# A change to a kernel

A Trainium2 kernel in Tile. Each change is traced through the code before it is run; then its result is given, and at the end why.

## The inputs

From the reference program:

~~~python
D_MODEL = 1024
BATCH = 1
SEQ = 256
DEPTH = 1
EPS = 1e-6
POOL_WINDOWS = (2, 4, 8, 16)
N_POOL_GROUPS = len(POOL_WINDOWS)
POOL_WIDTH = D_MODEL // 2
POOL_GC = POOL_WIDTH // N_POOL_GROUPS
HEAD_DIM = 64
N_Q_HEADS = (D_MODEL // 2) // HEAD_DIM
N_KV_HEADS = 2
GROUP = N_Q_HEADS // N_KV_HEADS
ATTN_WIDTH = N_Q_HEADS * HEAD_DIM
KV_WIDTH = N_KV_HEADS * HEAD_DIM
WINDOW = 128
BLOCK = 128
NEG_INF = -1e30
ROPE_THETA = 500000.0
ROT_DIM = HEAD_DIM // 4
N_BRANCHES = 2
GATE_WIDTH = N_BRANCHES * D_MODEL
IN_SPLITS = (POOL_WIDTH, POOL_WIDTH + ATTN_WIDTH, POOL_WIDTH + ATTN_WIDTH + KV_WIDTH,
             POOL_WIDTH + ATTN_WIDTH + 2 * KV_WIDTH)
IN_WIDTH = POOL_WIDTH + ATTN_WIDTH + 2 * KV_WIDTH + GATE_WIDTH
D_FF = 4 * D_MODEL
DEPTH_2 = 2
GRID_W = 64
CTX_LEN = 256
N_MIXERS = 3
FFN_HIDDEN = -(-8 * D_MODEL // (3 * 256)) * 256
CONV_WIDTH = 3
MLA_HEADS = D_MODEL // 64
MLA_Q_LORA = 3 * D_MODEL // 4
MLA_KV_LORA = D_MODEL // 4
MLA_NOPE = 64
MLA_ROPE = 32
def setup_inputs(seed=0):
    out = dict(first_inputs(seed))
    for name, value in second_inputs(seed + 1).items():
        if name != "x":
            out[name + "_2"] = value
    return out
def setup_inputs(seed=0):
    import zlib
    import numpy as np
    out = dict(_drawn_inputs(seed))
    spreads = {}
    factors = {'b_in': 3.151,
     'attn_sinks': 4.764,
     'ctx_2': 24.871,
     'norm_mix_g_2': 6.808,
     'norm_ffn_g_2': 64.0,
     'conv_b_2': 64.0,
     'mla_q_norm_g_2': 64.0,
     'mla_w_q_up_2': 10.459,
     'mla_kv_norm_g_2': 64.0,
     'mla_qn_nope_g_2': 64.0,
     'mla_qn_rope_g_2': 64.0,
     'mla_kn_nope_g_2': 64.0,
     'mla_kn_rope_g_2': 64.0,
     'c_ctx_2': 3.572,
     'mla_w_in_2': 2.849,
     'mla_w_kv_up_2': 2.822,
     'mla_w_out_2': 2.831}
    for name, (base, spread) in spreads.items():
        noise = np.random.default_rng([zlib.crc32(name.encode()), seed]).standard_normal(out[name].shape)
        drawn = base * np.exp(spread * noise) if base else spread * noise
        out[name] = jnp.asarray(drawn.astype(out[name].dtype))
    for name, factor in factors.items():
        out[name] = (out[name] * factor).astype(out[name].dtype)
    return out
~~~

## The kernel

This version passes the check below. Parts that the changes do not touch are left out, as marked.

~~~python
import math
from contextlib import ExitStack
import numpy as np
import concourse.bass as bass
import concourse.tile as tile
from concourse import mybir
from concourse._compat import with_exitstack
from concourse.masks import make_identity
F32 = mybir.dt.float32
F32R = mybir.dt.float32r
BF16 = mybir.dt.bfloat16
AF = mybir.ActivationFunctionType
ALU = mybir.AluOpType
AX = mybir.AxisListType
D = 1024
KC = 8
T = 256
EPS = 1e-6
FF = 2816
FC = FF // 128
NEG = -1e30
def _groups(total, step):
    return [(i, min(step, total - i)) for i in range(0, total, step)]
class Weight:
    def __init__(self, name, w, cw, nk):
        K, M = w.shape
        kcs = _groups(K // 128, nk)
        self.name, self.cw, self.nk = name, cw, K // 128
        self.tiles = []
# ... lines 30 to 41 left out
    def __init__(self):
        self.cols, self.n, self.at = [], 0, {}
    def add(self, name, a):
        a = a.reshape(128, -1)
        self.at[name] = (self.n, a.shape[1])
        self.cols.append(a)
        self.n += a.shape[1]
    def vec(self, name, v):
        self.add(name, v.reshape(-1, 128).T)
    def row(self, name, v):
        v = v.reshape(1, -1)
        self.add(name, np.broadcast_to(v, (128, v.shape[1])))
    def array(self):
        return np.ascontiguousarray(np.concatenate(self.cols, axis=1))
def _interleave(a, b, n):
    K = a.shape[0]
    return np.stack([a.reshape(K, -1, n), b.reshape(K, -1, n)], axis=2).reshape(K, -1)
def _layout(inp):
    f32 = np.float32
    W = {}
    def weight(name, w, cw=256, nk=4):
        W[name] = Weight(name, w, cw, nk)
# ... lines 64 to 116 left out
    col = np.tile(np.arange(64, dtype=f32), 4)
# ... lines 118 to 127 left out
    def tok(a):
        return np.ascontiguousarray(a[0].T.reshape(KC, 128, T).transpose(1, 0, 2).reshape(128, KC * T))
# ... lines 130 to 134 left out
def body(ctx: ExitStack, tc, W, pack, pack1, small_d, small1_d, mod_d, cs_d, x_d, ctx_d, out_d):
    nc = tc.nc
    PSUM = bass.MemoryType.PSUM
    const = ctx.enter_context(tc.tile_pool(name="const", bufs=1))
    wp = ctx.enter_context(tc.tile_pool(name="wp", bufs=4))
    xp = ctx.enter_context(tc.tile_pool(name="xp", bufs=9))
    sp = ctx.enter_context(tc.tile_pool(name="sp", bufs=2))
    tiny = ctx.enter_context(tc.tile_pool(name="tiny", bufs=3))
    mm = ctx.enter_context(tc.tile_pool(name="mm", bufs=6, space=PSUM))
    ms = ctx.enter_context(tc.tile_pool(name="ms", bufs=2, space=PSUM))
    nm = [0]
    pin = tc.keep_in_program_order
    def name(s):
        nm[0] += 1
        return f"{s}_{nm[0]}"
    def bank():
        return mm.tile([128, 512], F32, tag="mm", name=name("mm"))
    def misc():
        return ms.tile([128, 512], F32, tag="ms", name=name("ms"))
    def scratch(n=512, tag="s", bufs=3):
        return sp.tile([128, n], F32, tag=tag, name=name(tag), bufs=bufs)
    def small(n, tag="t"):
        return tiny.tile([128, n], F32, tag=tag, name=name(tag))
    warm = const.tile([128, 1], F32, name="warm")
    nc.vector.memset(warm, 0.0)
    nc.scalar.copy(warm, warm)
    sm = const.tile([128, pack.n], F32, name="sm")
    h = const.tile([128, KC, 2 * T], F32, name="h")
    xv = x_d.rearrange("p (c t) -> p c t", c=KC)
    g1 = pack.at["g_mix_pre"][0] + KC
    nc.scalar.dma_start(out=sm[:, 0:g1], in_=small_d[:, 0:g1])
    for i in range(4):
        nc.sync.dma_start(out=h[:, 2 * i : 2 * i + 2, 0:T], in_=xv[:, 2 * i : 2 * i + 2, :])
    b1p = tc.tile_pool(name="b1p", bufs=1)
    modp = tc.tile_pool(name="modp", bufs=1)
    mp = modp.__enter__()
    b1 = b1p.__enter__()
    sm1 = b1.tile([128, pack1.n], F32, name="sm1")
    def cst(n, i=None, cnt=1):
        t, p = (sm, pack) if n in pack.at else (sm1, pack1)
        o, k = p.at[n]
        return t[:, o : o + k] if i is None else t[:, o + i : o + i + cnt]
    ident = const.tile([128, 128], F32, name="ident")
    make_identity(nc, ident)
    ident32 = const.tile([128, 128], F32, name="ident32")
    nc.vector.tensor_scalar(out=ident32, in0=ident, scalar1=32.0, scalar2=None, op0=ALU.mult)
    ones = const.tile([128, 128], F32, name="ones")
    nc.vector.memset(ones, 1.0)
    onesr = const.tile([128, 128], F32R, name="onesr")
    nc.vector.tensor_copy(onesr, ones)
    mhalf = const.tile([128, 16], F32, name="mhalf")
    nc.vector.memset(mhalf, -0.5)
    def split(hi, lo, src):
        nc.scalar.copy(hi, src)
        nc.vector.tensor_tensor(out=lo, in0=src, in1=hi.bitcast(F32), op=ALU.subtract)
    def load(w, g, i=None):
        out = []
        for off, n, cols in W[w].tiles[g] if i is None else [W[w].tiles[g][i]]:
            sz = n * cols
            raw = wp.tile([128, sz], F32, tag="wr", name=name("wr"), bufs=3)
            nc.sync.dma_start(out=raw, in_=W[w].ap[off : off + 128 * sz].rearrange("(p c) -> p c", p=128))
            hi = wp.tile([128, sz], F32R, tag="wh", name=name("wh"))
            lo = wp.tile([128, sz], F32R, tag="wl", name=name("wl"))
            split(hi, lo, raw)
            hv, lv = (t.rearrange("p (k c) -> p k c", k=n) for t in (hi, lo))
            out += [(hv[:, k, :], lv[:, k, :]) for k in range(n)]
        return out
    def acc(o, pairs, start, stop):
        for i, (a, b) in enumerate(pairs):
            nc.tensor.matmul(o, a, b, start=start and i == 0, stop=stop and i == len(pairs) - 1, skip_group_check=True)
    def feat(ks, X, outs, seen=None):
        seen = set() if seen is None else seen
        for k in range(len(ks)):
            feat_k(ks, k, X, outs, seen)
    def feat_k(ks, k, X, outs, seen):
        (wh, wl), (xh, xl) = ks[k], X[k]
        for m, (o, b) in enumerate(outs):
            c = slice(m * 128, (m + 1) * 128)
            acc(o, ((wh[:, c], xh), (wh[:, c], xl), (wl[:, c], xh)), b not in seen, k == len(ks) - 1)
            seen.add(b)
    def toks(ks, X, outs):
        seen = set()
        for k, (wh, wl) in enumerate(ks):
            xh, xl = X[k]
            for o, b, t0 in outs:
                s = slice(t0, t0 + 128)
                acc(o, ((xh[:, s], wh), (xl[:, s], wh), (xh[:, s], wl)), b not in seen, k == len(ks) - 1)
                seen.add(b)
    def feat2(w, g, X):
        b = bank()
        feat(load(w, g), X, [(b[:, 0:T], 0), (b[:, T : 2 * T], 0)])
        return b
    def chunks(pool, tag, n):
        res = []
        for i in range((n + 1) // 2):
            t = pool.tile([128, 2, 2 * T], F32R, tag=tag, name=name(tag))
            res += [(t[:, 0, j * T : (j + 1) * T], t[:, 1, j * T : (j + 1) * T]) for j in range(2)]
        return res[:n]
    class Stats:
        def __init__(self, n=KC // 2):
            self.bank, self.n, self.i = misc(), n, 0
        def add(self, p):
            sq = scratch()
            nc.scalar.activation(sq.rearrange("p (c t) -> p c t", c=2), p, AF.Square)
            last = self.i == self.n - 1
            if last:
                parts = [(ones, sq)]
            else:
                hi = sp.tile([128, 512], F32R, tag="sqh", name=name("sqh"))
                lo = sp.tile([128, 512], F32R, tag="sql", name=name("sql"))
                split(hi, lo, sq)
                parts = [(onesr, hi), (onesr, lo)]
            for j in range(2):
                acc(self.bank[:, 0:T], [(o, x[:, j * T : (j + 1) * T]) for o, x in parts],
                    self.i == 0 and j == 0, last and j == 1)
            self.i += 1
        def done(self):
            var, r = small(2, "var"), small(2, "r")
            for t in range(2):
                nc.vector.scalar_tensor_tensor(out=scratch(T, "y")[:, 0:128], in0=self.bank[:, t * 128 : (t + 1) * 128],
                                               scalar=EPS * D, in1=ident, op0=ALU.add, op1=ALU.mult,
                                               accum_out=var[:, t : t + 1])
            nc.gpsimd.tensor_tensor(out=r, in0=var, in1=mhalf[:, 0:2], op=ALU.pow)
            rb = misc()
            for t in range(2):
                nc.tensor.matmul(rb[:, t * 128 : (t + 1) * 128], r[:, t : t + 1].to_broadcast([128, 128]), ident32,
                                 start=t == 0, stop=True, skip_group_check=True)
            return rb[:, 0:T], r
    def pair(s, i):
        return h[:, 2 * i : 2 * i + 2, s * T : (s + 1) * T]
    def norm(s, st, dst, gain, shift):
        rb, _ = st.done()
        for c in range(KC):
            y = scratch(T, "y")
            nc.vector.scalar_tensor_tensor(out=y, in0=h[:, c, s * T : (s + 1) * T], scalar=gain(c), in1=rb,
                                           op0=ALU.mult, op1=ALU.mult)
            hi, lo = dst[c]
            nc.scalar.activation(hi, y, AF.Identity, bias=shift(c))
            nc.vector.scalar_tensor_tensor(out=lo, in0=y, scalar=shift(c), in1=hi.bitcast(F32),
                                           op0=ALU.add, op1=ALU.subtract)
    def post(src, st, gain, then):
        rb, _ = st.done()
        for c in range(KC):
            y = scratch(T, "y")
            nc.vector.scalar_tensor_tensor(out=y, in0=src[:, c, :], scalar=gain(c), in1=rb, op0=ALU.mult, op1=ALU.mult)
            (nc.gpsimd if c % 2 else nc.vector).tensor_tensor(out=lat(c), in0=lat(c), in1=y, op=ALU.add)
            then(c)
    def gained(X, c, gain):
        hi, lo = X[c]
        nc.scalar.activation(hi, lat(c), AF.Copy, scale=gain(c))
        nc.vector.scalar_tensor_tensor(out=lo, in0=lat(c), scalar=gain(c), in1=hi.bitcast(F32),
                                       op0=ALU.mult, op1=ALU.subtract)
    def lat(c):
        return h[:, c, 0:T]
    def con(c):
        return h[:, c, T : 2 * T]
    def full(pool, tag, n):
        res = []
        for i in range(n):
            t = pool.tile([128, 2, 2 * T], F32R, tag=tag, name=name(tag))
            res.append((t[:, 0, :], t[:, 1, :]))
        return res
    def half(X, s):
        return [(a[:, s * T : (s + 1) * T], b[:, s * T : (s + 1) * T]) for a, b in X]
    def wide(w, g, X):
        b = [bank(), bank()]
        feat(load(w, g), X, [(b[0], 0), (b[1], 1)])
        return b
    def by_stream(w, gs, X, order):
        ks = [load(w, g) for g in gs]
        bs = [[bank(), bank()] for g in gs]
        seen = [set() for g in gs]
        for s in order:
            xs = half(X, s)
            if s == order[0]:
                for k in range(len(xs)):
                    for i in range(len(gs)):
                        feat_k(ks[i], k, xs, [(b[:, s * T : (s + 1) * T], m) for m, b in enumerate(bs[i])], seen[i])
            else:
                for i in range(len(gs)):
                    feat(ks[i], xs, [(b[:, s * T : (s + 1) * T], m) for m, b in enumerate(bs[i])], seen[i])
            yield s, bs
    def residual(b, c, l, g, s):
        v = (lat, con)[s](c)
        nc.vector.scalar_tensor_tensor(out=v, in0=b, scalar=mod(l, s, g)(c), in1=v, op0=ALU.mult, op1=ALU.add)
    mods = [[const.tile([128, 48], F32, name=f"mod{l}{s}") for s in range(2)] for l in range(2)]
    cs = mp.tile([128, 2 * D], F32, name="cs")
    def mod_steps(l, g, streams):
        for c in range(KC):
            raw = mp.tile([128, D], F32, tag="mr", name=name("mr"), bufs=2)
            o = (8 * g + c) * 128
            nc.sync.dma_start(out=raw, in_=mod_d[l][o : o + 128, :])
            for s in streams:
                junk = mp.tile([128, D], BF16, tag="mj", name=name("mj"))
# ... lines 329 to 340 left out
    def background():
        for s in (1, 0):
            for g in range(2):
                yield from mod_steps(0, g, (s,))
        for g in range(2, 6):
            yield from mod_steps(0, g, (0, 1))
        for g in range(6):
            yield from mod_steps(1, g, (0, 1) if g < 2 else (0,))
    bg = background()
    made = set()
    def tick(n=1):
        for _ in range(n):
            next(bg, None)
    def finish(*what):
        while not made.issuperset(what):
            tick()
    def mod(l, s, g):
        return lambda c: mods[l][s][:, 8 * g + c : 8 * g + c + 1]
    def vec(n):
        return lambda c: cst(n, c)
    mix = b1.tile([128, KC, T], F32, name="mix")
    rs = b1.tile([128, T], F32, name="rs")
    rs2 = rs.unsqueeze(1).to_broadcast([128, 2, T])
    with tc.tile_pool(name="at", bufs=1) as at:
        X = chunks(xp, "x", KC)
# ... lines 366 to 371 left out
        qkv = at.tile([128, 2, 768], F32, name="qkv")
        st = Stats()
        for g in (2, 0, 1):
            b = bank()
            toks(first if g == 2 else load("w_in", 2 + g), X, [(b[:, 0:T], 0, 0), (b[:, T : 2 * T], 0, 128)])
            if g == 2:
# ... lines 378 to 381 left out
                rt = b1.tile([128, 2], F32, name="rt")
# ... lines 383 to 393 left out
        rp = at.tile([128, 4, 2, 10, 8], F32, name="rp", tag="difs")
        rope = [rp[:, i] for i in range(4)]
# ... lines 396 to 399 left out
        kd = at.tile([128, 2, 2, 2, 64], F32, name="kd")
# ... lines 401 to 403 left out
        u = at.tile([128, 4, T], F32, name="u", tag="PT0")
# ... lines 405 to 410 left out
        sums = at.tile([128, 2, 4, T], F32, name="sums", tag="sums")
        difs = at.tile([128, 4, T], F32, name="difs", tag="difs")
        cur = u
        for g in range(4):
# ... lines 415 to 418 left out
            d = difs[:, g, :]
            nc.gpsimd.tensor_scalar(out=d, in0=nxt[:, g, :], scalar1=0.5 / w, scalar2=None, op0=ALU.mult)
            nc.gpsimd.tensor_tensor(out=d[:, 0:16], in0=nxt[:, g, 0:16], in1=cst("icnt", 16 * g, 16), op=ALU.mult)
            nc.gpsimd.tensor_tensor(out=d, in0=d, in1=u[:, g, :], op=ALU.subtract)
            cur = nxt
        qT = at.tile([128, 4, T], F32, name="qT")
        kT = at.tile([128, 2, T], F32, name="kT")
        for i in (2, 0, 1):
            b = bank()
            for j in range(2):
                for t in range(2):
                    src = qkv[:, t, (2 * i + j) * 128 : (2 * i + j + 1) * 128] if i < 2 else kd[:, t, j]
                    if i == 2:
                        src = src.rearrange("p a d -> p (a d)")
                    nc.tensor.transpose(b[:, (2 * j + t) * 128 : (2 * j + t + 1) * 128], src, ident)
            dst = qT[:, 2 * i : 2 * i + 2, :] if i < 2 else kT
            nc.scalar.copy(dst.rearrange("p j t -> p (j t)"), b)
        nc.sync.dma_start(out=cs, in_=cs_d)
        nc.sync.dma_start(out=h[:, :, T : 2 * T], in_=ctx_d.rearrange("p (c t) -> p c t", c=KC))
        gates = at.tile([128, 16, T], F32, name="gates")
        def gate(g):
            b = feat2("w_in", 5 + g, X)
            nc.vector.tensor_tensor(out=gates[:, 2 * g : 2 * g + 2, :], in0=b.rearrange("p (c t) -> p c t", c=2),
                                    in1=rs2, op=ALU.mult)
        S = [at.tile([128, 8, 128], F32, name="S0"), at.tile([128, 8, 256], F32, name="S1", tag="sums")]
        def scores(qb):
            nk = 128 * (qb + 1)
            per = 512 // nk
            for h0 in range(0, 8, per):
                b = bank()
                bv = b.rearrange("p (h k) -> p h k", h=per)
                for j in range(per):
                    pr = (h0 + j) % 4
                    r = slice(64 * ((h0 + j) // 4), 64 * ((h0 + j) // 4) + 64)
                    nc.tensor.matmul(bv[:, j, :], qT[r, pr, qb * 128 : qb * 128 + 128], kT[r, pr // 2, 0:nk],
                                     start=True, stop=True)
                m = cst("mask", 256 - nk, nk).unsqueeze(1).to_broadcast([128, per, nk])
                nc.vector.scalar_tensor_tensor(out=S[qb][:, h0 : h0 + per, :], in0=bv, scalar=0.125, in1=m,
                                               op0=ALU.mult, op1=ALU.add)
        def softmax(qb):
            nk = 128 * (qb + 1)
            mx, den, es = small(8, "mx"), small(8, "den"), small(8, "es")
            nc.vector.tensor_reduce(out=mx, in_=S[qb], axis=AX.X, op=ALU.max)
            nc.vector.tensor_tensor(out=mx, in0=mx, in1=cst("sinks"), op=ALU.max)
            nc.vector.tensor_tensor(out=es, in0=cst("sinks"), in1=mx, op=ALU.subtract)
# ... lines 464 to 473 left out
        PT = [at.tile([128, 8, 1, 128], F32, name="PT0", tag="PT0"), at.tile([128, 8, 2, 128], F32, name="PT1")]
        def weigh(qb):
            nk = 128 * (qb + 1)
            per = 512 // nk
            for h0 in range(0, 8, per):
                b = bank()
                for j in range(4):
                    hd, kb = h0 + j // (qb + 1), j % (qb + 1)
                    nc.tensor.transpose(b[:, j * 128 : (j + 1) * 128], S[qb][:, hd, kb * 128 : kb * 128 + 128], ident)
                nc.scalar.copy(PT[qb][:, h0 : h0 + per].rearrange("p h b q -> p (h b q)"), b)
# ... lines 484 to 495 left out
        YA = chunks(xp, "x", 4)
# ... lines 497 to 514 left out
        DX = chunks(xp, "x", 4)
        for g in range(4):
            split(DX[g][0], DX[g][1], difs[:, g, :])
        (wh, wl), = load("w_pool", 0)
        YP = chunks(xp, "x", 4)
# ... lines 520 to 529 left out
        M = chunks(xp, "x", KC)
# ... lines 531 to 549 left out
    with tc.tile_pool(name="hid", bufs=12) as hid:
        X = chunks(xp, "x", KC)
        st1 = Stats()
        def then(c):
            gained(X, c, vec("g_mlp_pre"))
            if c % 2:
                st1.add(pair(0, c // 2))
        post(mix, st, vec("g_mix_post"), then)
        rb, _ = st1.done()
        nc.vector.tensor_copy(rs, rb)
        def mlp_up(b):
            r = scratch()
            nc.vector.scalar_tensor_tensor(out=r.rearrange("p (c t) -> p c t", c=2),
                                           in0=b.rearrange("p (c t) -> p c t", c=2), scalar=0.0, in1=rs2,
                                           op0=ALU.max, op1=ALU.mult)
            nc.scalar.activation(r, r, AF.Square)
            t = hid.tile([128, 2, 2 * T], F32R, tag="x", name=name("hid"))
            split(t[:, 0, :], t[:, 1, :], r)
            return [(t[:, 0, j * T : (j + 1) * T], t[:, 1, j * T : (j + 1) * T]) for j in range(2)]
        for i in range(2):
            H = []
# ... lines 571 to 581 left out
            if i == 1:
                finish((0, 1, 0), (0, 1, 1))
                X = full(xp, "x", KC)
# ... lines 585 to 604 left out
    with tc.tile_pool(name="hid2", bufs=14) as hid:
        norm(0, st1, half(X, 0), mod(0, 0, 1), mod(0, 0, 0))
        M = full(hid, "x", KC)
        def conv(c, bc, bu):
            z = hid.tile([128, 512], F32, tag="z", name=name("z"), bufs=2)
            nc.scalar.copy(z, bc)
            nc.vector.tensor_tensor(out=z, in0=bu, in1=z, op=ALU.mult)
            y = scratch()
            zv, yv = (a.rearrange("p (s t) -> p s t", s=2) for a in (z, y))
            nc.scalar.activation(y, z, AF.Identity, scale=cst("ck1", c), bias=cst("cb", c))
            nc.vector.scalar_tensor_tensor(out=yv[:, :, 1:T], in0=zv[:, :, 0 : T - 1], scalar=cst("ck0", c),
                                           in1=yv[:, :, 1:T], op0=ALU.mult, op1=ALU.add)
            nc.vector.scalar_tensor_tensor(out=yv[:, :, 0 : T - 1], in0=zv[:, :, 1:T], scalar=cst("ck2", c),
                                           in1=yv[:, :, 0 : T - 1], op0=ALU.mult, op1=ALU.add)
            return y
# ... lines 620 to 635 left out
        sts = [Stats(), None]
        def settle(b, i, l, g, s, st):
            for j in range(2):
                residual(b[j][:, s * T : (s + 1) * T], 2 * i + j, l, g, s)
            st.add(pair(s, i))
# ... lines 641 to 648 left out
        X = full(xp, "x", KC)
        for s, bs in by_stream("conv_out", (2, 3), M, (0, 1)):
            if s == 1:
                sts[1] = Stats()
                for g in range(2):
                    sts[1].add(pair(1, g))
            for i in range(2):
                settle(bs[i], 2 + i, 0, 2, s, sts[s])
            norm(s, sts[s], half(X, s), mod(0, s, 4), mod(0, s, 3))
        def swiglu(bg_, bu):
            s = scratch()
            nc.scalar.activation(s, bg_, AF.Silu)
            nc.vector.tensor_tensor(out=s, in0=bu, in1=s, op=ALU.mult)
            hh, = full(hid, "x", 1)
            split(hh[0], hh[1], s)
            return hh
        for i in range(2):
            H = []
            f0 = 0
            if i == 0:
                f0 = 2
                for s, bs in by_stream("ffn_in0", (0, 1), X, (0, 1)):
                    pass
                H = [swiglu(*b) for b in bs]
            for f in range(f0, FC // 2):
                H.append(swiglu(*wide("ffn_in0", i * (FC // 2) + f, X)))
                tick(2)
            finish((0, 0, 5), (0, 1, 5))
            if i:
                sts = [Stats(), None]
            for g in range(4 - 2 * i):
                b = wide(f"ffn_down0{i}", g, H)
                for j in range(2):
                    for s in range(2):
                        residual(b[j][:, s * T : (s + 1) * T], 2 * g + j, 0, 5, s)
                if i:
                    sts[0].add(pair(0, g))
                tick(2)
        finish(*[(1, s, g) for s in range(2) for g in range(6) if s == 0 or g < 2])
        X = full(xp, "x", KC)
        for s, bs in by_stream("ffn_down01", (2, 3), H, (0, 1)):
            if s == 1:
                sts[1] = Stats()
                for g in range(2):
                    sts[1].add(pair(1, g))
            for i in range(2):
                settle(bs[i], 2 + i, 0, 5, s, sts[s])
            norm(s, sts[s], half(X, s), mod(1, s, 1), mod(1, s, 0))
    modp.__exit__(None, None, None)
    SC = 96.0 ** -0.5
    with tc.tile_pool(name="mla", bufs=1) as at:
        def rpow(src, n, width, shape=None):
            nc.vector.tensor_scalar(out=src, in0=src, scalar1=1.0 / width, scalar2=EPS, op0=ALU.mult, op1=ALU.add)
            nc.gpsimd.tensor_tensor(out=src, in0=src, in1=mhalf[:, 0:n] if shape is None else
                                    mhalf[:, 0:n].rearrange("p (a b) -> p a b", b=shape), op=ALU.pow)
        def turned(b, hi, lo, gain):
            nc.scalar.activation(hi, b, AF.Copy, scale=gain)
            nc.vector.scalar_tensor_tensor(out=lo, in0=b, scalar=gain, in1=hi.bitcast(F32),
                                           op0=ALU.mult, op1=ALU.subtract)
        qlat = at.tile([128, 2, 768], F32, name="qlat", tag="PTh", bufs=2)
        qss = at.tile([128, 2, 3], F32, name="qss")
        for g in range(3):
            b = bank()
            toks(load("mla_q", g), X, [(b[:, 0:256], 0, 0), (b[:, 256:512], 0, 128)])
            nc.vector.tensor_copy(qlat[:, :, g * 256 : (g + 1) * 256], b.rearrange("p (t c) -> p t c", t=2))
            for t in range(2):
                sq = scratch(T, "y")
                nc.scalar.activation(sq, b[:, t * T : (t + 1) * T], AF.Square, accum_out=qss[:, t, g : g + 1])
        qsq = at.tile([128, 2], F32, name="qsq")
        nc.vector.tensor_reduce(out=qsq, in_=qss, axis=AX.X, op=ALU.add)
        rpow(qsq, 2, 768)
        kvl = at.tile([128, 4, 288], F32, name="kvl", tag="Ka")
        ssq = at.tile([128, 2, 4], F32, name="ssq")
        bs = [bank() for _ in range(4)]
        toks(load("mla_kv", 0), X, [(b[:, 0:288], i, 128 * i) for i, b in enumerate(bs)])
        for t in range(4):
            nc.vector.tensor_copy(kvl[:, t, :], bs[t][:, 0:288])
            for o, (a, e) in enumerate(((0, 256), (256, 288))):
                sq = scratch(T, "y")
                nc.scalar.activation(sq[:, 0 : e - a], bs[t][:, a:e], AF.Square, accum_out=ssq[:, o, t : t + 1])
        rpow(ssq[:, 0], 4, 256)
        rpow(ssq[:, 1], 4, 32)
        QX = chunks(xp, "x", 6)
        for t in range(2):
            nc.scalar.activation(qlat[:, t, :], qlat[:, t, :], AF.Copy, scale=qsq[:, t : t + 1])
        for c in range(6):
            b = misc()
            for t in range(2):
                nc.tensor.transpose(b[:, t * 128 : (t + 1) * 128], qlat[:, t, c * 128 : (c + 1) * 128], ident)
            turned(b[:, 0:T], *QX[c], cst("qng", c))
        KX = full(xp, "x", 2)
        for t in range(4):
            nc.scalar.activation(kvl[:, t, 0:256], kvl[:, t, 0:256], AF.Copy, scale=ssq[:, 0, t : t + 1])
        for c in range(2):
            b = misc()
            for t in range(4):
                nc.tensor.transpose(b[:, t * 128 : (t + 1) * 128], kvl[:, t, c * 128 : (c + 1) * 128], ident)
            turned(b, *KX[c], cst("kvng", c))
        def axial(x, n):
            tmp = at.tile([128, 2, 4, 32], F32, tag="rope", name="rope", bufs=2)[:, :, 0:n, :]
            co = cst("cos2").rearrange("p (t d) -> p t d", t=2)
            si = cst("sin2").rearrange("p (t d) -> p t d", t=2)
            for j in range(4):
                a, b = slice(8 * j, 8 * j + 8), slice(8 * (j ^ 1), 8 * (j ^ 1) + 8)
                nc.vector.tensor_tensor(out=tmp[:, :, :, a], in0=x[:, :, :, b],
                                        in1=si[:, :, a].unsqueeze(2).to_broadcast([128, 2, n, 8]), op=ALU.mult)
            nc.vector.tensor_tensor(out=x, in0=x, in1=co.unsqueeze(2).to_broadcast([128, 2, n, 32]), op=ALU.mult)
            nc.vector.tensor_tensor(out=x, in0=x, in1=tmp, op=ALU.add)
        kpe = at.tile([128, 4, 32], F32, name="kpe")
        for t in range(4):
            nc.vector.scalar_tensor_tensor(out=kpe[:, t, :], in0=kvl[:, t, 256:288], scalar=ssq[:, 1, t : t + 1],
                                           in1=cst("krg"), op0=ALU.mult, op1=ALU.mult)
        axial(kpe[:, 0:2, :].unsqueeze(2), 1)
        zero = at.tile([128, 64], F32, name="zero")
        nc.vector.memset(zero, 0.0)
        Vs = []
        for i in range(2):
            v = [at.tile([128, 4, 2, 3, 64], F32R, name=f"V{i}{j}") for j in range(2)]
            for t in v:
                nc.vector.tensor_copy(t[:, :, :, 1, :], zero.unsqueeze(1).unsqueeze(1).to_broadcast([128, 4, 2, 64]))
            Vs.append(v)
        qgain = at.tile([96, 1], F32, name="qgain")
        nc.vector.tensor_scalar(out=qgain, in0=cst("qgain")[0:96], scalar1=SC, scalar2=None, op0=ALU.mult)
        OX = chunks(xp, "x", KC)
        Ks, Qs = {}, {}
        def project(hg):
            qb_ = [bank() for _ in range(2)]
            toks(load("mla_qup", hg), QX, [(b[:, 0:384], i, 128 * i) for i, b in enumerate(qb_)])
            qr = at.tile([128, 2, 2, 4], F32, name="qr", tag="qr", bufs=2)
            Qa = at.tile([128, 2, 4, 96], F32, name="Qa", tag="Qa")
            bvs = [b[:, 0:384].rearrange("p (h d) -> p h d", h=4) for b in qb_]
            for t, bv in enumerate(bvs):
                sv = scratch()[:, 0:384].rearrange("p (h d) -> p h d", h=4)
                nc.scalar.activation(sv, bv, AF.Square)
                nc.vector.tensor_reduce(out=qr[:, 0, t, :], in_=sv[:, :, 0:64], axis=AX.X, op=ALU.add)
                nc.vector.tensor_reduce(out=qr[:, 1, t, :], in_=sv[:, :, 64:96], axis=AX.X, op=ALU.add)
            rpow(qr[:, 0], 8, 64, 4)
            rpow(qr[:, 1], 8, 32, 4)
            yield
            for t, bv in enumerate(bvs):
                for o, (a, e) in enumerate(((0, 64), (64, 96))):
                    nc.vector.tensor_tensor(out=Qa[:, t, :, a:e], in0=bv[:, :, a:e],
                                            in1=qr[:, o, t, :].unsqueeze(2).to_broadcast([128, 4, e - a]),
                                            op=ALU.mult)
            qp = Qa[:, :, :, 64:96]
            nc.vector.tensor_tensor(out=qp, in0=qp, in1=cst("qrg").unsqueeze(1).unsqueeze(1).to_broadcast([128, 2, 4, 32]),
                                    op=ALU.mult)
            axial(qp, 4)
            ks = load("mla_kvup", hg)
            kr = at.tile([128, 4, 4], F32, name="kr", tag="kr", bufs=2)
            Ka = at.tile([128, 4, 4, 96], F32, name="Ka", tag="Ka")
            nc.gpsimd.tensor_copy(Ka[:, :, :, 64:96], kpe.unsqueeze(2).to_broadcast([128, 4, 4, 32]))
            Ks[hg], Qs[hg] = Ka, Qa
            for u_ in range(2):
                yield
                kb = [bank() for _ in range(2)]
                toks(ks, KX, [(b, i, 128 * (2 * u_ + i)) for i, b in enumerate(kb)])
                bvs = [b.rearrange("p (h d) -> p h d", h=4) for b in kb]
                for i, bv in enumerate(bvs):
                    t = 2 * u_ + i
                    sv = scratch(T, "y").rearrange("p (h d) -> p h d", h=4)
                    nc.scalar.activation(sv, bv[:, :, 0:64], AF.Square)
                    nc.vector.tensor_reduce(out=kr[:, t, :], in_=sv, axis=AX.X, op=ALU.add)
                    vh, vl = (v[:, t, :, 0:3:2, :] for v in Vs[hg % 2])
                    split(vh, vl, bv[:, :, 64:128].rearrange("p (a b) d -> p a b d", a=2))
                rpow(kr[:, 2 * u_ : 2 * u_ + 2, :], 8, 64, 4)
                for i, bv in enumerate(bvs):
                    t = 2 * u_ + i
                    nc.vector.tensor_tensor(out=Ka[:, t, :, 0:64], in0=bv[:, :, 0:64],
                                            in1=kr[:, t, :].unsqueeze(2).to_broadcast([128, 4, 64]), op=ALU.mult)
        def turn(p):
            Ka, Qa = Ks[p // 2], Qs[p // 2]
            kts = []
            b = bank()
            for i in range(2):
                for t in range(2):
                    nc.tensor.transpose(b[0:96, (2 * i + t) * 128 : (2 * i + t + 1) * 128],
                                        Qa[:, t, 2 * (p % 2) + i, :], ident)
            qt = at.tile([96, 2, 512], F32R, name="QT", tag="QT", bufs=2)
            turned(b[0:96, :], qt[:, 0, :], qt[:, 1, :], qgain)
            for i in range(2):
                b = bank()
                for t in range(4):
                    nc.tensor.transpose(b[0:96, t * 128 : (t + 1) * 128], Ka[:, t, 2 * (p % 2) + i, :], ident)
                kt = at.tile([96, 2, 512], F32R, name="KT", tag="KT", bufs=4)
                turned(b[0:96, :], kt[:, 0, :], kt[:, 1, :], cst("kgain")[0:96])
                kts.append(kt)
            return qt, kts
        def scores(n):
            p, i, t = n // 4, n // 2 % 2, n % 2
            qt, kts = turned_[p]
            kt = kts[i]
            b = bank()
            q = slice(i * T + t * 128, i * T + (t + 1) * 128)
            acc(b, ((qt[:, 0, q], kt[:, 0, :]), (qt[:, 0, q], kt[:, 1, :]), (qt[:, 1, q], kt[:, 0, :])), True, True)
            mx, den = small(1, "mx1"), small(1, "den1")
            nc.vector.tensor_reduce(out=mx, in_=b, axis=AX.X, op=ALU.max, negate=True)
            P = at.tile([128, 512], F32, name="P", tag="P", bufs=3)
# ... lines 847 to 853 left out
        def weigh(n):
            p, i, t = n // 4, n // 2 % 2, n % 2
            if t == 0:
                PTs[n // 2] = [at.tile([128, 4, T], F32R, name=x, tag=x, bufs=2) for x in ("PTh", "PTl")]
                if i == 0:
                    outs[p] = misc()
            ph, pl = PTs[n // 2]
            b = bank()
            for k in range(4):
                nc.tensor.transpose(b[:, k * 128 : (k + 1) * 128], Ps[n][:, k * 128 : (k + 1) * 128], ident)
            c = slice(t * 128, (t + 1) * 128)
            split(ph[:, :, c], pl[:, :, c], b.rearrange("p (k q) -> p k q", k=4))
        def values(n):
            p, i = n // 4, n // 2 % 2
            ph, pl = PTs[n // 2]
            vh, vl = Vs[p // 2 % 2]
            bo = outs[p]
            for k in range(4):
                v1, v2 = (v[:, k, p % 2, i : i + 2, :].rearrange("p a d -> p (a d)") for v in (vh, vl))
                acc(bo[:, 0:T], ((v1, ph[:, k, :]), (v1, pl[:, k, :]), (v2, ph[:, k, :])),
                    i == 0 and k == 0, i == 1 and k == 3)
            if i == 1:
                split(*OX[p], bo[:, 0:T])
        Ps, PTs, outs, turned_ = {}, {}, {}, {}
        for _ in project(0):
            pass
        turned_[0] = turn(0)
        turned_[1] = turn(1)
        ahead = None
        mb = []
        def project_out(k):
            if k == 0:
                mb.extend(bank() for _ in range(4))
            (wh, wl), = load("mla_out", 0, k)
            for g in range(4):
                xh, xl = OX[k]
                for j in range(2):
                    c = slice((2 * g + j) * 128, (2 * g + j + 1) * 128)
                    acc(mb[g][:, j * T : (j + 1) * T], ((wh[:, c], xh), (wh[:, c], xl), (wl[:, c], xh)),
                        k == 0 and j == 0, k == KC - 1)
        for n in range(32 + 3):
            hg, j = n // 8, n % 8
            if n < 32:
                scores(n)
                if j == 1 and hg > 0:
                    turned_[2 * hg + 1] = turn(2 * hg + 1)
                if j == 2 and hg < 3:
                    ahead = project(hg + 1)
                if j >= 2 and hg < 3:
                    next(ahead, None)
                if j == 6 and hg < 3:
                    turned_[2 * hg + 2] = turn(2 * hg + 2)
            if 0 <= n - 2 < 32:
                weigh(n - 2)
# ... lines 908 to 912 left out
        project_out(7)
        st = Stats()
        for g in range(4):
            for j in range(2):
                residual(mb[g][:, j * T : (j + 1) * T], 2 * g + j, 1, 2, 0)
            st.add(pair(0, g))
    with tc.tile_pool(name="hid3", bufs=11) as hid:
        X = chunks(xp, "x", KC)
        norm(0, st, X, mod(1, 0, 4), mod(1, 0, 3))
        H = chunks(hid, "x", FC)
        for f in range(FC):
            b = feat2("ffn_in1", f, X)
            s = scratch(T, "y")
            nc.scalar.activation(s, b[:, 0:T], AF.Silu)
            nc.vector.tensor_tensor(out=s, in0=b[:, T : 2 * T], in1=s, op=ALU.mult)
            split(H[f][0], H[f][1], s)
        ov = out_d.rearrange("p (c t) -> p c t", c=KC)
        for g in range(4):
            b = feat2("ffn_down1", g, H)
            for j in range(2):
                residual(b[:, j * T : (j + 1) * T], 2 * g + j, 1, 5, 0)
            nc.scalar.dma_start(out=ov[:, 2 * g : 2 * g + 2, :], in_=h[:, 2 * g : 2 * g + 2, 0:T])
def kernel(**inputs):
    import concourse.bacc as _bacc
    from concourse.bass_utils import run_bass_kernel_spmd as _run
    inp = {n: np.asarray(v) for n, v in inputs.items() if not n.startswith("diff_")}
    W, pack, pack1, modt, cs, xt, ct = _layout(inp)
    nc = _bacc.Bacc("TRN2", target_bir_lowering=False, num_devices=1)
    arrays = {}
    def dram(n, a):
        arrays[n] = np.ascontiguousarray(a)
        return nc.dram_tensor(n, a.shape, mybir.dt.from_np(a.dtype), kind="ExternalInput").ap()
    for w in W.values():
        w.ap = dram(f"w_{w.name}_dram", w.array)
    small_d = dram("small_dram", pack.array())
    small1_d = dram("small1_dram", pack1.array())
    mod_d = [dram(f"mod{l}_dram", m) for l, m in enumerate(modt)]
    cs_d = dram("cs_dram", cs)
    x_d = dram("x_dram", xt)
    ctx_d = dram("ctx_dram", ct)
    out_d = nc.dram_tensor("out_dram", (128, KC * T), F32, kind="ExternalOutput").ap()
    with tile.TileContext(nc) as tc:
        body(tc, W, pack, pack1, small_d, small1_d, mod_d, cs_d, x_d, ctx_d, out_d)
    r = _run(nc, [arrays], core_ids=[0])
    o = np.asarray(r.results[0]["out_dram"])
    return np.ascontiguousarray(o.reshape(128, KC, T).transpose(2, 1, 0).reshape(1, T, D))
~~~

## The check

Each version is built for the chip and then run in the instruction-level simulator with its race detector on. The run must end, and the outputs must be finite and agree with the reference within bounds. A version can fail by a data race, a semaphore race, a deadlock, NaN or inf, wrong values, a read of memory that it has not written, or a refusal by the build. The simulator fills memory that was never written with NaN and refuses most reads of bytes that still belong to an earlier tile. Tile gives a tile its slot at its first write; tiles of one tag take their slots in the order in which the code first writes them, while other ready work may be reordered; a deadlock over slots is found when the kernel is built.

## Change 1, to the kernel above

~~~diff
--- before.py
+++ after.py
@@ -1,5 +1,6 @@
 import math
 from contextlib import ExitStack
+from itertools import chain
 import numpy as np
 import concourse.bass as bass
 import concourse.tile as tile
@@ -159,13 +160,15 @@
     nc.vector.memset(warm, 0.0)
     nc.scalar.copy(warm, warm)
     sm = const.tile([128, pack.n], F32, name="sm")
-    h = const.tile([128, KC, 2 * T], F32, name="h")
+    h = const.tile([128, KC, T], F32, name="h")
     xv = x_d.rearrange("p (c t) -> p c t", c=KC)
     g1 = pack.at["g_mix_pre"][0] + KC
     nc.scalar.dma_start(out=sm[:, 0:g1], in_=small_d[:, 0:g1])
     for i in range(4):
-        nc.sync.dma_start(out=h[:, 2 * i : 2 * i + 2, 0:T], in_=xv[:, 2 * i : 2 * i + 2, :])
+        nc.sync.dma_start(out=h[:, 2 * i : 2 * i + 2, :], in_=xv[:, 2 * i : 2 * i + 2, :])
     b1p = tc.tile_pool(name="b1p", bufs=1)
+    hcp = tc.tile_pool(name="hcp", bufs=1)
+    hc = hcp.__enter__().tile([128, KC, T], F32, name="hc")
     modp = tc.tile_pool(name="modp", bufs=1)
     mp = modp.__enter__()
     b1 = b1p.__enter__()
@@ -261,12 +264,12 @@
                                  start=t == 0, stop=True, skip_group_check=True)
             return rb[:, 0:T], r
     def pair(s, i):
-        return h[:, 2 * i : 2 * i + 2, s * T : (s + 1) * T]
+        return (h, hc)[s][:, 2 * i : 2 * i + 2, :]
     def norm(s, st, dst, gain, shift):
         rb, _ = st.done()
         for c in range(KC):
             y = scratch(T, "y")
-            nc.vector.scalar_tensor_tensor(out=y, in0=h[:, c, s * T : (s + 1) * T], scalar=gain(c), in1=rb,
+            nc.vector.scalar_tensor_tensor(out=y, in0=(h, hc)[s][:, c, :], scalar=gain(c), in1=rb,
                                            op0=ALU.mult, op1=ALU.mult)
             hi, lo = dst[c]
             nc.scalar.activation(hi, y, AF.Identity, bias=shift(c))
@@ -285,9 +288,9 @@
         nc.vector.scalar_tensor_tensor(out=lo, in0=lat(c), scalar=gain(c), in1=hi.bitcast(F32),
                                        op0=ALU.mult, op1=ALU.subtract)
     def lat(c):
-        return h[:, c, 0:T]
+        return h[:, c, :]
     def con(c):
-        return h[:, c, T : 2 * T]
+        return hc[:, c, :]
     def full(pool, tag, n):
         res = []
         for i in range(n):
@@ -434,7 +437,7 @@
             dst = qT[:, 2 * i : 2 * i + 2, :] if i < 2 else kT
             nc.scalar.copy(dst.rearrange("p j t -> p (j t)"), b)
         nc.sync.dma_start(out=cs, in_=cs_d)
-        nc.sync.dma_start(out=h[:, :, T : 2 * T], in_=ctx_d.rearrange("p (c t) -> p c t", c=KC))
+        nc.sync.dma_start(out=hc, in_=ctx_d.rearrange("p (c t) -> p c t", c=KC))
         gates = at.tile([128, 16, T], F32, name="gates")
         def gate(g):
             b = feat2("w_in", 5 + g, X)
@@ -674,27 +677,23 @@
                 H.append(swiglu(*wide("ffn_in0", i * (FC // 2) + f, X)))
                 tick(2)
             finish((0, 0, 5), (0, 1, 5))
-            if i:
-                sts = [Stats(), None]
             for g in range(4 - 2 * i):
                 b = wide(f"ffn_down0{i}", g, H)
                 for j in range(2):
                     for s in range(2):
                         residual(b[j][:, s * T : (s + 1) * T], 2 * g + j, 0, 5, s)
-                if i:
-                    sts[0].add(pair(0, g))
                 tick(2)
         finish(*[(1, s, g) for s in range(2) for g in range(6) if s == 0 or g < 2])
         X = full(xp, "x", KC)
-        for s, bs in by_stream("ffn_down01", (2, 3), H, (0, 1)):
-            if s == 1:
-                sts[1] = Stats()
-                for g in range(2):
-                    sts[1].add(pair(1, g))
+        for s, bs in by_stream("ffn_down01", (2, 3), H, (1, 0)):
+            sts[s] = Stats()
+            for g in range(2):
+                sts[s].add(pair(s, g))
             for i in range(2):
                 settle(bs[i], 2 + i, 0, 5, s, sts[s])
             norm(s, sts[s], half(X, s), mod(1, s, 1), mod(1, s, 0))
     modp.__exit__(None, None, None)
+    hcp.__exit__(None, None, None)
     SC = 96.0 ** -0.5
     with tc.tile_pool(name="mla", bufs=1) as at:
         def rpow(src, n, width, shape=None):
@@ -705,39 +704,21 @@
             nc.scalar.activation(hi, b, AF.Copy, scale=gain)
             nc.vector.scalar_tensor_tensor(out=lo, in0=b, scalar=gain, in1=hi.bitcast(F32),
                                            op0=ALU.mult, op1=ALU.subtract)
-        qlat = at.tile([128, 2, 768], F32, name="qlat", tag="PTh", bufs=2)
-        qss = at.tile([128, 2, 3], F32, name="qss")
-        for g in range(3):
-            b = bank()
-            toks(load("mla_q", g), X, [(b[:, 0:256], 0, 0), (b[:, 256:512], 0, 128)])
-            nc.vector.tensor_copy(qlat[:, :, g * 256 : (g + 1) * 256], b.rearrange("p (t c) -> p t c", t=2))
-            for t in range(2):
-                sq = scratch(T, "y")
-                nc.scalar.activation(sq, b[:, t * T : (t + 1) * T], AF.Square, accum_out=qss[:, t, g : g + 1])
-        qsq = at.tile([128, 2], F32, name="qsq")
-        nc.vector.tensor_reduce(out=qsq, in_=qss, axis=AX.X, op=ALU.add)
-        rpow(qsq, 2, 768)
-        kvl = at.tile([128, 4, 288], F32, name="kvl", tag="Ka")
+        kvl = at.tile([128, 4, 288], F32, name="kvl", tag="Ka", bufs=2)
         ssq = at.tile([128, 2, 4], F32, name="ssq")
-        bs = [bank() for _ in range(4)]
-        toks(load("mla_kv", 0), X, [(b[:, 0:288], i, 128 * i) for i, b in enumerate(bs)])
-        for t in range(4):
-            nc.vector.tensor_copy(kvl[:, t, :], bs[t][:, 0:288])
-            for o, (a, e) in enumerate(((0, 256), (256, 288))):
-                sq = scratch(T, "y")
-                nc.scalar.activation(sq[:, 0 : e - a], bs[t][:, a:e], AF.Square, accum_out=ssq[:, o, t : t + 1])
+        ks = load("mla_kv", 0)
+        for ts in ((2, 3), (0, 1)):
+            bs = [bank() for _ in ts]
+            toks(ks, X, [(b[:, 0:288], t, 128 * t) for t, b in zip(ts, bs)])
+            for t, b in zip(ts, bs):
+                nc.vector.tensor_copy(kvl[:, t, :], b[:, 0:288])
+                for o, (i, e) in enumerate(((0, 256), (256, 288))):
+                    sq = scratch(T, "y")
+                    nc.scalar.activation(sq[:, 0 : e - i], b[:, i:e], AF.Square, accum_out=ssq[:, o, t : t + 1])
         rpow(ssq[:, 0], 4, 256)
         rpow(ssq[:, 1], 4, 32)
-        QX = chunks(xp, "x", 6)
-        for t in range(2):
-            nc.scalar.activation(qlat[:, t, :], qlat[:, t, :], AF.Copy, scale=qsq[:, t : t + 1])
-        for c in range(6):
-            b = misc()
-            for t in range(2):
-                nc.tensor.transpose(b[:, t * 128 : (t + 1) * 128], qlat[:, t, c * 128 : (c + 1) * 128], ident)
-            turned(b[:, 0:T], *QX[c], cst("qng", c))
-        KX = full(xp, "x", 2)
-        for t in range(4):
+        KX = full(at, "kx", 2)
+        for t in (2, 3, 0, 1):
             nc.scalar.activation(kvl[:, t, 0:256], kvl[:, t, 0:256], AF.Copy, scale=ssq[:, 0, t : t + 1])
         for c in range(2):
             b = misc()
@@ -745,7 +726,7 @@
                 nc.tensor.transpose(b[:, t * 128 : (t + 1) * 128], kvl[:, t, c * 128 : (c + 1) * 128], ident)
             turned(b, *KX[c], cst("kvng", c))
         def axial(x, n):
-            tmp = at.tile([128, 2, 4, 32], F32, tag="rope", name="rope", bufs=2)[:, :, 0:n, :]
+            tmp = at.tile([128, 2, 4, 32], F32, tag="rope", name="rope")[:, :, 0:n, :]
             co = cst("cos2").rearrange("p (t d) -> p t d", t=2)
             si = cst("sin2").rearrange("p (t d) -> p t d", t=2)
             for j in range(4):
@@ -759,6 +740,26 @@
             nc.vector.scalar_tensor_tensor(out=kpe[:, t, :], in0=kvl[:, t, 256:288], scalar=ssq[:, 1, t : t + 1],
                                            in1=cst("krg"), op0=ALU.mult, op1=ALU.mult)
         axial(kpe[:, 0:2, :].unsqueeze(2), 1)
+        qlat = at.tile([128, 2, 768], F32, name="qlat", tag="PTh", bufs=2)
+        qss = at.tile([128, 2, 3], F32, name="qss")
+        for g in range(3):
+            b = bank()
+            toks(load("mla_q", g), X, [(b[:, 0:256], 0, 0), (b[:, 256:512], 0, 128)])
+            nc.vector.tensor_copy(qlat[:, :, g * 256 : (g + 1) * 256], b.rearrange("p (t c) -> p t c", t=2))
+            for t in range(2):
+                sq = scratch(T, "y")
+                nc.scalar.activation(sq, b[:, t * T : (t + 1) * T], AF.Square, accum_out=qss[:, t, g : g + 1])
+        qsq = at.tile([128, 2], F32, name="qsq")
+        nc.vector.tensor_reduce(out=qsq, in_=qss, axis=AX.X, op=ALU.add)
+        rpow(qsq, 2, 768)
+        QX = chunks(xp, "x", 6)
+        for t in range(2):
+            nc.scalar.activation(qlat[:, t, :], qlat[:, t, :], AF.Copy, scale=qsq[:, t : t + 1])
+        for c in range(6):
+            b = misc()
+            for t in range(2):
+                nc.tensor.transpose(b[:, t * 128 : (t + 1) * 128], qlat[:, t, c * 128 : (c + 1) * 128], ident)
+            turned(b[:, 0:T], *QX[c], cst("qng", c))
         zero = at.tile([128, 64], F32, name="zero")
         nc.vector.memset(zero, 0.0)
         Vs = []
@@ -771,7 +772,7 @@
         nc.vector.tensor_scalar(out=qgain, in0=cst("qgain")[0:96], scalar1=SC, scalar2=None, op0=ALU.mult)
         OX = chunks(xp, "x", KC)
         Ks, Qs = {}, {}
-        def project(hg):
+        def queries(hg):
             qb_ = [bank() for _ in range(2)]
             toks(load("mla_qup", hg), QX, [(b[:, 0:384], i, 128 * i) for i, b in enumerate(qb_)])
             qr = at.tile([128, 2, 2, 4], F32, name="qr", tag="qr", bufs=2)
@@ -794,13 +795,14 @@
             nc.vector.tensor_tensor(out=qp, in0=qp, in1=cst("qrg").unsqueeze(1).unsqueeze(1).to_broadcast([128, 2, 4, 32]),
                                     op=ALU.mult)
             axial(qp, 4)
+            Qs[hg] = Qa
+        def keys(hg):
             ks = load("mla_kvup", hg)
             kr = at.tile([128, 4, 4], F32, name="kr", tag="kr", bufs=2)
-            Ka = at.tile([128, 4, 4, 96], F32, name="Ka", tag="Ka")
+            Ka = at.tile([128, 4, 4, 96], F32, name="Ka", tag="Ka", bufs=2)
             nc.gpsimd.tensor_copy(Ka[:, :, :, 64:96], kpe.unsqueeze(2).to_broadcast([128, 4, 4, 32]))
-            Ks[hg], Qs[hg] = Ka, Qa
+            Ks[hg] = Ka
             for u_ in range(2):
-                yield
                 kb = [bank() for _ in range(2)]
                 toks(ks, KX, [(b, i, 128 * (2 * u_ + i)) for i, b in enumerate(kb)])
                 bvs = [b.rearrange("p (h d) -> p h d", h=4) for b in kb]
@@ -816,6 +818,7 @@
                     t = 2 * u_ + i
                     nc.vector.tensor_tensor(out=Ka[:, t, :, 0:64], in0=bv[:, :, 0:64],
                                             in1=kr[:, t, :].unsqueeze(2).to_broadcast([128, 4, 64]), op=ALU.mult)
+                yield
         def turn(p):
             Ka, Qa = Ks[p // 2], Qs[p // 2]
             kts = []
@@ -875,9 +878,12 @@
             if i == 1:
                 split(*OX[p], bo[:, 0:T])
         Ps, PTs, outs, turned_ = {}, {}, {}, {}
-        for _ in project(0):
+        for work in (keys(0), queries(0)):
+            for _ in work:
+                pass
+        turned_[0] = turn(0)
+        for _ in keys(1):
             pass
-        turned_[0] = turn(0)
         turned_[1] = turn(1)
         ahead = None
         mb = []
@@ -898,7 +904,7 @@
                 if j == 1 and hg > 0:
                     turned_[2 * hg + 1] = turn(2 * hg + 1)
                 if j == 2 and hg < 3:
-                    ahead = project(hg + 1)
+                    ahead = chain(queries(hg + 1), keys(hg + 1)) if hg else queries(1)
                 if j >= 2 and hg < 3:
                     next(ahead, None)
                 if j == 6 and hg < 3:
@@ -931,7 +937,7 @@
             b = feat2("ffn_down1", g, H)
             for j in range(2):
                 residual(b[:, j * T : (j + 1) * T], 2 * g + j, 1, 5, 0)
-            nc.scalar.dma_start(out=ov[:, 2 * g : 2 * g + 2, :], in_=h[:, 2 * g : 2 * g + 2, 0:T])
+            nc.scalar.dma_start(out=ov[:, 2 * g : 2 * g + 2, :], in_=h[:, 2 * g : 2 * g + 2, :])
 def kernel(**inputs):
     import concourse.bacc as _bacc
     from concourse.bass_utils import run_bass_kernel_spmd as _run
~~~

### Trace

1. The diff, in order.
 - `chain` is imported.
 - `h` becomes `[128, KC, T]`. A new tile `hc` `[128, KC, T]` comes from the new pool `hcp`. `pair`, `norm`, `lat`, `con`, the context DMA and the output DMA follow it.
 - In the layer-0 ffn, the early `sts` for stream 0 is gone. `by_stream("ffn_down01", ...)` runs in order (1, 0), with `Stats` made per stream (`ms` banks).
 - `hcp.__exit__` comes after `modp.__exit__`.
 - The `mla` head handles `kvl` before `qlat`. Tag `Ka` goes to bufs=2, tag `rope` goes to 1, and `KX` moves from `xp` tag "x" to pool `at` tag "kx".
 - `project` is split into `queries` and `keys`, with `keys(1)` run ahead of the loop.

2. Pool nesting. `hcp` is entered first, then `modp`, then `b1`. After the hid2 block come `modp.__exit__` and `hcp.__exit__`, which is last in, first out for those two. The exit of `b1p` lies in left-out lines and is unchanged by the diff. After `hcp` closes, the remaining calls are `residual(..., 1, 2, 0)`, `pair(0, g)`, `norm(0, ...)`, `residual(..., 1, 5, 0)` and the output DMA from `h`. All use stream 0, so `hc` is not touched after its release.

3. Who writes `hc` before it is read? `nc.sync.dma_start(out=hc, in_=ctx_d.rearrange(...))` has shape [128, 8, 256] on both sides. Stream-1 readers come later, and Tile adds the dependency. The slices `[:, 2*i:2*i+2, :]` are contiguous runs of 512, the shape that `sq.rearrange("p (c t) -> p c t", c=2)` expects. Clean.

4. `ffn_down01` in order (1, 0). The first trip has s=1: `sts[1] = Stats()`, adds of g=0 and 1, then `settle` for i=0 and 1, which makes 4 adds. With n=4 the fourth has `last` true at `self.i == 3`. The residuals for columns 0..3 of both streams were written by the `for g in range(4 - 2 * i)` loop at i=1 (g=0, 1), so the early adds read finished data. The second trip has s=0 and the same counts. `ms` has two slots: the stats bank, then `rb`. The next `Stats` bank takes the slot of the first, whose last reader in `done()` is the `var` pass. No cycle there.
 In `by_stream`, `seen[i]` is shared between streams. The bank's start flag is raised once, by stream 1; stream 0 then lands on columns whose bits are clear and overwrites. The Trainium skill's PSUM page states this: without the first flag, a clear bit means overwrite, per quadrant and column. `first_mm` clears the whole bank, and it was issued before either group wrote. Sound.

5. Generator arithmetic. For hg=0, `ahead = queries(1)`: j=2 runs to its yield, j=3 finishes it, and later `next` calls return None. `Ks[1]` was set by `keys(1)` before the loop, so `turn(2)` at j=6 finds both. For hg=1, the chain at j=2 reaches the queries yield; j=3 finishes queries and runs `keys(2)` u_=0; j=4 runs u_=1; j=5 exhausts it; j=6 calls `turn(4)`, where `Ks[2]` and `Qs[2]` exist. hg=2 behaves alike. The names are all present.

6. Tag "Ka" with two slots. First writes run in order `kvl`, `Ka0`, `Ka1`, `Ka2`, `Ka3`. `Ka1` needs `kvl` released. The last readers of `kvl` are the transposes into `KX` and the `kpe` products, all in code before `keys(0)`. `Ka2` needs `Ka0`, last read by `turn(1)`, before the loop. Taken alone, the tag is free of a cycle, provided that the `KX` work before it completes.

7. Tag "kx". How many slots does it have? The pool is `tc.tile_pool(name="mla", bufs=1)`. `full` does `t = pool.tile([128, 2, 2 * T], F32R, tag=tag, name=name(tag))` for each i with no `bufs` argument. `KX = full(at, "kx", 2)` therefore makes two tiles, kx_a and kx_b, under one tag with one slot. The other uses of `full` draw on pools with bufs=9 and 14; the old `KX` used `xp` with 9. The new call has nothing equivalent.

8. Follow the slot. The loop `for c in range(2)` writes `KX[0]` by `turned(b, *KX[0], ...)`, and kx_a takes the slot. At c=1 the first write of `KX[1]` (`nc.scalar.activation(hi, b, AF.Copy, scale=gain)`) needs a slot, so it waits for kx_a to be released. A release depends on every accessor of kx_a. Besides the instructions of `turned`, those accessors are the matmuls of `toks(ks, KX, ...)` in `keys(0)`, `keys(1)`, `keys(2)` and `keys(3)`, each reading `X[0]` for k=0.
 Within one `toks`, k=0 reads kx_a and k=1 reads kx_b. The second u_ trip of `keys(0)` reads kx_a again, after kx_b was read in the first.

9. Can reordering help? Could all kx_a matmuls of every `keys` go before any kx_b matmul? The `bank()` tiles holding u_=0 of `keys(0)` stay open until their k=1 matmuls close the groups, and their evacuation reads the finished sum. There are 4 hg × 2 u_ × 2 = 16 such banks against 6 slots of tag "mm", first written in code order. Later banks need earlier ones released, which needs the k=1 matmuls, which need kx_b. Also `keys(3)` writes V tiles after earlier `values` calls have read them, and those depend on kx_b data. The cycle closes on every schedule: kx_b waits for the release of kx_a; that release waits for the later matmuls on kx_a; those wait for banks and data produced from kx_b.

10. Space, since `mla` changed. Bytes per partition:
 - `wp` at 4096 a tile: 11 × 4096 = 45056 (exact widths sit in left-out lines). `xp`: 36864. `sp`: 6144 + 3072 + 8192 = 17408.
 - `const` without `sm`: 8192 for `h`, 2048 for four 128-wide tiles, 768 for mods, about 70 more, and `tiny`.
 - `mla`: PTh 12288, PTl 8192, Ka 12288, Qa 3072, V 24576, QT 8192, KT 16384, P 6144, kx 4096, rope 1024, small tiles about 1300.
 - Change against before: −8192 (`h` upper half) + 6144 (Ka) + 4096 (kx, one slot) − 1024 (rope) = +1024.
 The printed parts come near 208 KB of the about 208 KiB that the skill's SBUF page gives as usable. `sm`'s width is in `_layout`, left out, so the total cannot be formed. A refusal for space is possible but not shown.

11. Other moved reads. `qlat` in tag PTh (2 slots) is released after the `QX` transposes, before `PTs` needs its second slot. X's last readers are now the `mla_q` matmuls. `QX` takes 3 of the 9 "x" slots after X's 8, and X is released without help from `QX`. `kvl` loops over ts (2, 3), (0, 1) and fills all four t before `rpow(ssq[:, 0], 4, 256)`. No fault there.

12. Weighing. The stream split, the PSUM flags and the generator schedule hold. The one certain fault is that two long-lived `KX` tiles share the single "kx" slot: the second can never be first written while the first has readers that depend on it. Slot allocation at build meets this on every schedule. A space refusal from 1 KiB of growth remains a lesser possibility. The forecast is a deadlock over slots.

Verdict before the run: it deadlocks (chance of passing: 4 in 100).

### Result

The version deadlocked.

~~~text
DeadlockException: Deadlock detected!
Tile Ka_10025 (needed by I-10026, InstTensorCopy from kernel.py::803) is waiting for a slot of tag 'Ka' (without tag= or offset=, a tile's tag is its name) of pool 'mla' (bufs=2); all of that tag's slots are held by Ka_9293, Ka_9464.
Tile kx_1460_9000 (needed by I-9017, InstActivation from kernel.py::704) is waiting for a slot of tag 'kx' of pool 'mla' (bufs=1); all of that tag's slots are held by kx_1459_8999.
Tile wh_1562_9595 (needed by I-9597, InstTensorCopy from kernel.py::191) is waiting for a slot of tag 'wh' of pool 'wp' (bufs=4); all of that tag's slots are held by wh_1504_9288, wh_1531_9459, wh_1556_9583, wh_1559_9589.
Tile wr_1614_9915 (needed by I-9916, InstDMACopy from kernel.py::198) is waiting for a slot of tag 'wr' of pool 'wp' (bufs=3); all of that tag's slots are held by wr_1561_9593, wr_1608_9903, wr_1611_9909.
If the tiles on a line above must be live at the same time, raise bufs= for their tag or give some of them another tag.
  line 960, in kernel: with tile.TileContext(nc) as tc:
~~~

## Trying a fix

Steps 7 to 9 found this: in the message, kx_1460_9000 waits at line 704 for the single `kx` slot, held by kx_1459_8999; the other three waits follow from it. Each KX tile needs its own slot; moving `qlat` to tag `Ka` offsets the 4096 bytes.

~~~diff
--- before.py
+++ after.py
@@ -718,5 +718,5 @@
         rpow(ssq[:, 0], 4, 256)
         rpow(ssq[:, 1], 4, 32)
-        KX = full(at, "kx", 2)
+        KX = full(at, "kx0", 1) + full(at, "kx1", 1)
         for t in (2, 3, 0, 1):
             nc.scalar.activation(kvl[:, t, 0:256], kvl[:, t, 0:256], AF.Copy, scale=ssq[:, 0, t : t + 1])
@@ -741,5 +741,5 @@
                                            in1=cst("krg"), op0=ALU.mult, op1=ALU.mult)
         axial(kpe[:, 0:2, :].unsqueeze(2), 1)
-        qlat = at.tile([128, 2, 768], F32, name="qlat", tag="PTh", bufs=2)
+        qlat = at.tile([128, 2, 768], F32, name="qlat", tag="Ka", bufs=2)
         qss = at.tile([128, 2, 3], F32, name="qss")
         for g in range(3):
~~~

Two tags give both KX tiles a slot. `qlat` and `Ka` each take 6144 bytes; without `qlat`, the two `PTh` slots shrink from 6144 to 4096, paying for the second KX tile. First writes become `kvl`, `qlat`, `Ka0`, `Ka1`; `qlat` is last read by the QX transposes, before `keys(0)`. Space stays 1024 bytes above the original, and left-out widths keep a refusal possible, though less likely than a pass. Chance of passing: 85 in 100.

The patched version passed the check.

The pass confirms that `KX` needed two slots, and with them the three other waits are gone; the patched version was not run on a chip. The patch cures the fault and keeps the change's order of work. The two tags were not run without moving `qlat`, so the need for that move is not proven; the move makes `Ka0` wait for `kvl` and `Ka1` for `qlat`. A `bufs` argument in `full` would also give two slots.

## Why change 1 failed

The rule that decides the case is that tiles of one tag share that tag's `bufs` slots, which number as the pool's `bufs` says unless the `tile` call gives its own, so tiles that must be live together need as many slots. It comes from the code with the message. In the kernel before the change, `KX = full(xp, "x", 2)` drew on a pool with `bufs=9`, which protected these lines.

On a chip. The build stops while the instructions are being ordered, so no program exists and nothing reaches a chip.

The trace in hindsight. The trace's forecast was right, and steps 7 to 9 decided it: one slot for two tiles, then the reason why reordering cannot help.

Step 6 made tag `Ka` depend on the `KX` work. The message fits that for the later tiles: its `Ka` slots are held by two tiles named `Ka`, which are filled from matmuls on both `KX` tiles. It also shows that `kvl` had already been released, so that release did not need the second `KX` tile: the last readers of `kvl` write to `misc()` banks and `kpe`.

Step 10 left space open because the width of `sm` is in left-out lines and the `wp` widths were assumed. The patched version settles it for the failing version's total: the second slot adds 4096 bytes, moving `qlat` off `PTh` saves 4096, and that total was accepted. The stream order, PSUM flags and generator schedule, cleared in steps 4 and 5, stand in the patched version.

To carry over. When a change puts several tiles under one tag of a pool, directly or through a helper such as `full`, compare the number of them that must be live together with the `bufs` of that tag, which is the pool's unless the `tile` call gives one, and follow the first tile's last reader to see whether it depends on the second.
